# A change to a kernel

A Trainium2 kernel in raw Bass. Each change is traced through the code before it is run; then its result is given, and at the end why.

## The inputs

From the reference program:

~~~python
D_MODEL = 1024
BATCH = 1
SEQ = 128
DEPTH = 2
DEC_BATCH = 1
DEC_SEQ = 256
PAST_LEN = 128
GRID_W = 64
HEAD_DIM = 64
MIX_WIDTH = D_MODEL
GROUP_WIDTH = MIX_WIDTH // 4
ATTN_HEADS = GROUP_WIDTH // HEAD_DIM
ATTN_KV_HEADS = ATTN_HEADS // 2
ATTN_GROUP = ATTN_HEADS // ATTN_KV_HEADS
NA_HEADS = GROUP_WIDTH // HEAD_DIM
NA_KH = 8
NA_KW = 16
FOURIER_HEADS = 4
FOURIER_HEAD_W = GROUP_WIDTH // FOURIER_HEADS
POOL_WINDOWS = (2, 4, 8, 16)
POOL_GROUP_W = GROUP_WIDTH // len(POOL_WINDOWS)
Q_BLOCK = 128
ROPE_THETA = 10000.0
ATTN_SCALE = HEAD_DIM ** -0.5
PEER_HEADS = 8
PEER_N_KEYS = 128
PEER_N_EXPERTS = PEER_N_KEYS * PEER_N_KEYS
PEER_KEY_DIM = 256
PEER_TOPK = 16
PEER_CHUNK = 128
ALPHA = (2 * DEPTH) ** 0.25
BETA = (8 * DEPTH) ** -0.25
LN_EPS = 1e-6
RMS_EPS = 1e-6
ADA_CHUNKS = 6
A_Q_W = ATTN_HEADS * HEAD_DIM
A_KV_W = ATTN_KV_HEADS * HEAD_DIM
IN_SPLITS = (A_Q_W, A_KV_W, A_KV_W, GROUP_WIDTH, GROUP_WIDTH, GROUP_WIDTH, GROUP_WIDTH, GROUP_WIDTH)
~~~

The reference program's inputs, by name, type and shape:

~~~text
x_prompt: float32 [1, 128, 1024]
x_sample: float32 [1, 256, 1024]
cache_attn_k: float32 [1, 2, 128, 2, 64]
cache_attn_v: float32 [1, 2, 128, 2, 64]
cache_na_k: float32 [1, 2, 128, 4, 64]
cache_na_v: float32 [1, 2, 128, 4, 64]
c: float32 [1, 1024]
c_ctx: float32 [1024]
w_ada: float32 [2, 1024, 6144]
b_ada: float32 [2, 6144]
w_in: float32 [2, 1024, 1792]
q_norm_g: float32 [2, 64]
k_norm_g: float32 [2, 64]
w_fourier: float32 [2, 256, 256]
na_bias: float32 [2, 4, 15, 31]
w_pool: float32 [2, 4, 64, 64]
pool_scale: float32 [2, 256]
w_out: float32 [2, 1024, 1024]
ln1_g: float32 [2, 1024]
ln1_b: float32 [2, 1024]
ln2_g: float32 [2, 1024]
ln2_b: float32 [2, 1024]
peer_wq: float32 [2, 1024, 2048]
peer_k1: float32 [2, 128, 128]
peer_k2: float32 [2, 128, 128]
peer_u: float32 [2, 16384, 1024]
peer_v: float32 [2, 16384, 1024]
~~~

## The kernel

This version passes the check below. Parts that the changes do not touch are left out, as marked.

~~~python
from contextlib import ExitStack
import concourse.bass as bass
from concourse import mybir
F32 = mybir.dt.float32
U32 = mybir.dt.uint32
ALU = mybir.AluOpType
ACT = mybir.ActivationFunctionType
AX_X = mybir.AxisListType.X
P = 128
D = 1024
KC = D // P
DEPTH = 2
HD = 64
GRID_W = 64
NA_KH = 8
NA_KW = 16
NB = 3
T = NB * P
KEYS = 3 * P
HEADS = 8
TOPK = 16
PICKS = HEADS * TOPK
N_KEYS = 128
EXPERTS = N_KEYS * N_KEYS
ALPHA = (2 * DEPTH) ** 0.25
EPS = 1e-6
WT = 256
RING = 3
SLOTS = 4
GROUP = 4
DIAGS = 8
LOW = -3.0e38
ADA_T, IN_T, OUT_T, Q_T = 24, 7, 4, 8
BIASES, SMALLS, CACHES = 2, 13, 20
PARTS = [(0, 8), (8, 12), (12, 20), (20, 24)]
SH1, SC1, G1, SH2, SC2, G2 = (KC * i for i in range(6))
T_AQ, T_AKV, T_FX, T_NQ, T_NK, T_NV, T_PX = range(7)
CHAINS = [[0], [1, 2]]
STAGES = [(l, c) for l in range(DEPTH) for c in range(2)]
TURNS = DEPTH * NB
TOTAL = TURNS * PICKS
BASE = [0, PICKS, 3 * PICKS, 4 * PICKS, 6 * PICKS]
SIDES = 12
DOT_AHEAD = 6
WEIGHT_AHEAD = 2
START = [-1000, BASE[0], BASE[1] + 134, BASE[2] + 3]
PITCH = [2, 2, 3, 2]
def ada_at(l, i):
    if l == 0:
        return START[0] - 40 + 5 * i if i < PARTS[0][1] else START[0] + 6 + 3 * (i - PARTS[0][1])
    return BASE[1] + 6 + 5 * i
def col_count(l, i):
    return l * (ADA_T + 1) + i + 1 + (i >= PARTS[0][1])
class Plan:
    def __init__(self, s):
# ... lines 56 to 60 left out
        self.units = 5 * self.nb + 4
        self.lo, self.hi = self.bs[0] * P, (self.bs[-1] + 1) * P
        self.width = self.nb * P
        self.norm = START[s]
# ... lines 65 to 72 left out
    def unit(self, j, i):
        return sum(2 if t in (T_NQ, T_NK) else self.nb for t in range(j)) + i
PLANS = [Plan(s) for s in range(len(STAGES))]
def late_at(s, h):
    return BASE[s] + max(0, 16 * h - 22)
def projs_before(s):
    return sum(PLANS[i].units + SIDES for i in range(s))
def outs_before(s):
    return sum(OUT_T * PLANS[i].nb for i in range(s))
LN_LOADS = [(-1000, 0, 1, [0, 1]),
# ... lines 83 to 87 left out
LN_LAST = [e[3][-1] for e in LN_LOADS[:-1]]
def turn_of(l, b):
    return l * NB + b
def stream(b):
    return 0 if b == 0 else 1
def tile_at(tile):
    kind, s, j = tile
    if kind == "ada":
        return ada_at(s, j), 0
    p = PLANS[s]
    return (p.proj + p.pitch * p.unit(j, 0) if kind == "in" else p.out + p.pitch * p.nb * j), 1
TILES = sorted([("ada", l, j) for l in range(DEPTH) for j in range(ADA_T)]
               + [(kind, s, j) for s in range(len(STAGES)) for kind, n in (("in", IN_T), ("out", OUT_T)) for j in range(n)],
               key=tile_at)
class Steps:
    def __init__(self, eng):
        self.eng, self.taken, self.given = eng, {}, {}
    def take(self, sem, n=1, unit=1):
        k = self.taken[sem.name] = self.taken.get(sem.name, 0) + n
        self.eng.wait_ge(sem, k * unit)
    def free(self, sem, depth):
        k = self.taken[sem.name] = self.taken.get(sem.name, 0) + 1
        if k > depth:
            self.eng.wait_ge(sem, k - depth)
    def give(self, ins, sem):
        self.given[sem.name] = self.given.get(sem.name, 0) + 1
        ins.then_inc(sem, 1)
    def step(self, ins, sem):
        self.give(ins, sem)
        self.eng.wait_ge(sem, self.given[sem.name])
class Beside:
    def __init__(self, *programs):
        self.programs = [[p, next(p, None)] for p in programs]
    def until(self, t):
        while True:
            due = [e for e in self.programs if e[1] is not None and e[1] <= t]
            if not due:
                return
            first = min(due, key=lambda e: e[1])
            first[1] = next(first[0], None)
def program(nc, ins, outs):
    with ExitStack() as ctx:
        def sb(name, shape, dt=F32):
            return ctx.enter_context(nc.sbuf_tensor(name, shape, dt))
        def sem(name):
            return ctx.enter_context(nc.semaphore(name))
        ps = ctx.enter_context(nc.psum_tensor("ps", [P, 8, 512], F32))
        ps_y = ps[:, 0:2, :].rearrange("p a n -> p (a n)")
        ps_turn = ps[:, 2:4, :].rearrange("p a n -> p (a n)")
        ps_sc = [ps[:, 2 + i, :] for i in range(2)]
        ps_proj = [ps[:, 4 + i, :] for i in range(2)]
        ps_q = ps[:, 6, :]
        ps_pt = ps[:, 7, 0:3 * P]
        ps_o = ps[:, 7, 3 * P:4 * P]
        ps_rows = [[ps[:, i, :] for i in range(2)], ps_proj]
        ps_cols = [ps[:, 6, 0:146], ps[:, 7, 0:146]]
        x = sb("x", [P, NB, D])
        hT = sb("hT", [P, KC, T])
        mixT = hT
        h2 = sb("h2", [P, NB, D])
        xhat = h2
        ring = sb("ring", [P, RING, KC, WT])
        q_tile = sb("q_tile", [P, KC, WT])
        ada_row = sb("ada_row", [2, 2, WT])
        ada_raw = sb("ada_raw", [P, 146])
        p_scale = ada_raw[:, 144:146]
        ada = sb("ada", [P, 6 * KC, 2])
        gate = sb("gate", [P, 2, D])
        ln_g = sb("ln_g", [P, D])
        ln_b = sb("ln_b", [P, D])
        stats = sb("stats", [P, NB, 2, 6])
        mv = sb("mv", [P, NB, 2])
        rstd = sb("rstd", [P, NB])
        stats_y = sb("stats_y", [P, 2, 6])
        mv_y = sb("mv_y", [P, 2])
        rstd_y = sb("rstd_y", [P, 1])
        eps = sb("eps", [P, 1])
        ident = sb("ident", [P, P])
        silu_c = sb("silu_c", [P, 2, KC])
        dftL = sb("dftL", [P, 2, 2, 2 * P])
        dftP = sb("dftP", [P, 2, P])
        dftC = sb("dftC", [P, 2, P])
        poolL = sb("poolL", [P, 4, 2, 2 * P])
        poolP = sb("poolP", [P, 4, P])
        rope = sb("rope", [P, 2, 2, HD])
        na_mask = sb("na_mask", [P, 2, 2 * P])
        iota16 = sb("iota16", [P, TOPK])
        b_row = sb("b_row", [6 * KC + 2, P])
# ... lines 176 to 180 left out
        k12 = sb("k12", [P, 2, P])
        k12T = sb("k12T", [P, 2, P])
        qk = sb("qk", [P, 2, 6, HD])
        av = sb("av", [P, 3, P])
# ... lines 185 to 193 left out
        soft = sb("soft", [P, 2, 2, KEYS])
        prob, probT = soft[:, 0], soft[:, 1]
        sq = soft[:, 0].rearrange("p s n -> p (s n)").rearrange("p (b h d) -> p b h d", b=2, h=6)
        product = soft[:].rearrange("p a s n -> p (a s n)")[:, 0:D]
        crow = soft[0:2 * KC, 1, 0, 0:P]
        rot = sb("rot", [P, 6, HD])
        mixed = rot[:].rearrange("p h d -> p (h d)")[:, 0:WT]
        nmax = sb("nmax", [P, 2])
        psums = sb("psums", [P, 2])
        qT = sb("qT", [P, 2, 4 * P])
        best = sb("best", [P, NB, 2, HEADS, TOPK])
        best_i = sb("best_i", [P, NB, 2, HEADS, TOPK], U32)
        scr = sb("scr", [P, 4, P])
        cand = sb("cand", [P, TOPK * TOPK])
        cand2 = sb("cand2", [P, TOPK * TOPK])
        same = sb("same", [P, 2, TOPK, TOPK])
        pos = sb("pos", [P, TOPK], U32)
        pos_ij = sb("pos_ij", [P, 2, TOPK], U32)
        pos_f = sb("pos_f", [P, 2, TOPK])
# ... lines 213 to 226 left out
        q_tile_in = sem("q_tile_in")
        consts_in = sem("consts_in")
        x_in = [sem(f"x_in{i}") for i in range(2)]
        tables_in = [sem(f"tables_in{i}") for i in range(2)]
        bias_in = [sem(f"bias_in{l}") for l in range(DEPTH)]
        cache_in = [sem(f"cache_in{l}") for l in range(DEPTH)]
        small_in = [sem(f"small_in{l}") for l in range(DEPTH)]
        small_used = sem("small_used")
        ln_in = sem("ln_in")
        ln_used = sem("ln_used")
        iota_ready = sem("iota_ready")
        silu_ready = sem("silu_ready")
        row_done = sem("row_done")
        row_copied = sem("row_copied")
        col_done = sem("col_done")
        col_copied = sem("col_copied")
        ada_ready = sem("ada_ready")
        bias_ready = sem("bias_ready")
        var_ready = sem("var_ready")
        std_ready = sem("std_ready")
        var_y_ready = sem("var_y_ready")
        std_y_ready = sem("std_y_ready")
        turn_ready = sem("turn_ready")
        turn_free = sem("turn_free")
        proj_ready = sem("proj_ready")
        proj_free = sem("proj_free")
# ... lines 253 to 276 left out
        qT_ready = sem("qT_ready")
# ... lines 278 to 297 left out
        def side_at(s, kind, n):
            b = PLANS[s].bs[0]
            nb = PLANS[s].nb
            flat = h2[:, b:b + nb, :].rearrange("p b d -> p (b d)")
            if kind == "fx":
                return flat[:, n * 2 * P:(n + 1) * 2 * P]
            if kind == "px":
                return flat[:, (nb + n) * 2 * P:(nb + n + 1) * 2 * P]
            return flat[:, nb * 4 * P + n * nb * P:nb * 4 * P + (n + 1) * nb * P]
        def load_small(eng, l):
            def load(dst, src, s):
                eng.dma_start(dst, src).then_inc(s, 16)
            load(b_row[0:6 * KC, :], ins["b_ada"][l].rearrange("(k p) -> k p", p=P), bias_in[l])
            load(b_row[6 * KC:6 * KC + 2, :], ins["pool_scale"][l].rearrange("(c p) -> c p", p=P), bias_in[l])
            for h in range(6):
                g = ins["q_norm_g" if h < 4 else "k_norm_g"][l:l + 1, :]
                load(qk_g[:, h, :], g.to_broadcast([P, HD]), small_in[l])
            load(k12[:, 0, :], ins["peer_k1"][l], small_in[l])
            load(k12[:, 1, :], ins["peer_k2"][l], small_in[l])
            load(wf[:], ins["w_fourier"][l].rearrange("(c p) n -> p c n", p=P), small_in[l])
            for g in range(4):
                load(wp[64 * (g % 2):64 * (g % 2) + 64, g // 2, :], ins["w_pool"][l, g], small_in[l])
        def load_caches(eng, l):
            def load(dst, src):
                eng.dma_start(dst, src).then_inc(cache_in[l], 16)
            load(cache_k[:, 0:P], ins["cache_attn_k"][0, l].rearrange("t h d -> t (h d)"))
            load(cache_k[:, P:3 * P], ins["cache_na_k"][0, l].rearrange("t h d -> t (h d)"))
            load(av[:, 2, :], ins["cache_attn_v"][0, l].rearrange("t h d -> t (h d)"))
            load(nv[:, 2, :], ins["cache_na_v"][0, l].rearrange("t h d -> t (h d)"))
            for r in range(4):
                for h in range(4):
                    load(na_b[64 * (r % 2):64 * (r % 2) + 64, r // 2, h, :].rearrange("p (a b) -> p a b", a=4),
                         ins["na_bias_slid"][l, h, :, NA_KH - 1 - r:NA_KH + 3 - r, :])
        @block.sync
        def _(sp):
            for n, (kind, s, j) in enumerate(TILES):
                if n >= RING:
                    was, ws, wj = TILES[n - RING]
                    if was == "ada":
                        sp.wait_ge(row_done, ws * ADA_T + wj + 1)
                    elif was == "in":
                        sp.wait_ge(proj_ready, projs_before(ws) + PLANS[ws].unit(wj + 1, 0))
                    else:
                        sp.wait_ge(mo_ready, outs_before(ws) + (wj + 1) * PLANS[ws].nb)
                if kind == "ada" and s == 1 and j == 0:
                    sp.wait_ge(small_used, 1)
                    load_small(sp, 1)
                    load_caches(sp, 1)
                l = s if kind == "ada" else STAGES[s][0]
                sp.dma_start(ring[:, n % RING], w_view[kind][l][:, :, j * WT:(j + 1) * WT]).then_inc(w_landed[n % RING], 16)
        @block.gpsimd
        def _(pool):
            nc.gpsimd.memset(eps[:], EPS)
            nc.gpsimd.iota(iota16[:], [[1, TOPK]], base=0, channel_multiplier=0,
                           allow_small_or_imprecise_dtypes=True).then_inc(iota_ready, 1)
            load_small(pool, 0)
            for t, name in ((dftP, "const_dft_prompt"), (dftC, "const_dft_channel"), (poolP, "const_pool_prompt")):
                pool.dma_start(t[:], ins[name]).then_inc(tables_in[0], 16)
            pool.wait_ge(row_done, PARTS[0][1])
            load_caches(pool, 0)
            for t, name in ((rope, "const_rope"), (na_mask, "const_na_mask"), (dftL, "const_dft_latent"),
                            (poolL, "const_pool_latent")):
                pool.dma_start(t[:], ins[name]).then_inc(tables_in[1], 16)
            def gather_u(n):
                turn, k = n // PICKS, n % PICKS
                if k % TOPK == 0:
                    pool.wait_ge(idx_ready[turn % 2], turn // 2 * HEADS + k // TOPK + 1)
                if n >= SLOTS:
                    pool.wait_ge(u_free, n - SLOTS + 1)
                nc.gpsimd.indirect_dma_start(u_rows[:, n % SLOTS, :], None, table_u,
                                             bass.IndirectOffsetOnAxis(idx[:, turn % NB, k:k + 1], 0)).then_inc(u_landed[n % SLOTS], 16)
            def gather_v(n):
                turn, k = n // PICKS, n % PICKS
                if n >= SLOTS:
                    pool.wait_ge(v_free, n - SLOTS + 1)
                nc.gpsimd.indirect_dma_start(v_rows[:, n % SLOTS, :], None, table_v,
                                             bass.IndirectOffsetOnAxis(idx[:, turn % NB, k:k + 1], 0)).then_inc(v_landed[n % SLOTS], 16)
            for n in range(TOTAL + SLOTS):
                if n < TOTAL:
                    gather_u(n)
                if n >= SLOTS:
                    gather_v(n - SLOTS)
        @block.scalar
        def _(act):
            st = Steps(act)
            def load(dst, src, s):
                act.dma_start(dst, src).then_inc(s, 16)
            def load_ln(l, which):
                load(ln_g[:], ins[f"ln{which}_g"][l:l + 1, :].to_broadcast([P, D]), ln_in)
                load(ln_b[:], ins[f"ln{which}_b"][l:l + 1, :].to_broadcast([P, D]), ln_in)
            def load_q(l, h):
                load(q_tile[:], w_view["q"][l][:, :, h * WT:(h + 1) * WT], q_tile_in)
            load(ident[:], ins["const_ident"], consts_in)
            load(crow[0:KC, :], ins["c_ctx"].rearrange("(k p) -> k p", p=P), consts_in)
            load(crow[KC:2 * KC, :], ins["c"][0].rearrange("(k p) -> k p", p=P), consts_in)
            load(x[:, 0, :], ins["x_prompt"][0], x_in[0])
            st.take(turn_ready)
            st.step(nc.scalar.activation(silu_c[:], ps_turn[:, 0:2 * KC].rearrange("p (s k) -> p s k", s=2),
                                         ACT.Silu), turn_free)
            act.sem_inc(silu_ready, 1)
            def modulation(l):
                for p, (lo, hi) in enumerate(PARTS):
                    for i in range(lo, hi):
                        yield ada_at(l, i) + 1
                        act.wait_ge(row_done, l * ADA_T + i + 1)
                        if i >= 2:
                            act.wait_ge(col_done, col_count(l, i - 2))
                        st.give(nc.scalar.copy(ada_row[:, i % 2, :], ps_rows[l][i % 2][0:2, 0:WT]), row_copied)
                    yield ada_at(l, hi - 1) + 4
                    act.wait_ge(col_done, col_count(l, hi - 1) + (p == 0))
                    if p == 0:
                        nc.scalar.copy(ada_raw[:, 96:146], ps_cols[l][:, 96:146])
                    nc.scalar.copy(ada_raw[:, 4 * lo:4 * hi], ps_cols[l][:, 4 * lo:4 * hi]).then_inc(col_copied, 1)
                    if l == 0 and p == 0:
                        load_ln(0, 1)
                        load_q(0, 0)
                        load(x[:, 1:3, :], ins["x_sample"][0].rearrange("(b p) d -> p b d", p=P), x_in[1])
            def roots(s):
                T_ = PLANS[s]
                def root(t_, scale=1.0):
                    st.take(var_ready)
                    st.give(nc.scalar.activation(t_, t_, ACT.Sqrt, bias=eps[:], scale=scale), std_ready)
                for i, b in enumerate(T_.bs):
                    yield T_.norm + 3 * i
# ... lines 422 to 428 left out
            def roots_y():
                for turn in range(TURNS):
                    yield (turn + 1) * PICKS + 2
                    st.take(var_y_ready)
                    st.give(nc.scalar.activation(rstd_y[:], rstd_y[:], ACT.Sqrt, bias=eps[:]), std_y_ready)
            def gates(s):
                st.take(turn_ready)
                st.step(nc.scalar.copy(gate[:, s, :], ps_turn), turn_free)
                act.sem_inc(gate_ready, 1)
            def modulate(b, sh, sc):
                st.take(turn_ready)
                for k in range(KC):
                    ins_ = nc.scalar.activation(hT[:, k, b * P:(b + 1) * P], ps_turn[:, k * P:(k + 1) * P], ACT.Identity,
                                                bias=ada[:, sh + k, stream(b):stream(b) + 1],
                                                scale=ada[:, sc + k, stream(b):stream(b) + 1])
                st.step(ins_, turn_free)
                act.sem_inc(hT_ready, 1)
            def query(s, h):
                w = PLANS[s].width
                st.take(q_ready)
                st.step(nc.scalar.copy(qT[:, h % 2, 0:2 * w], ps_q[:, 0:2 * w]), qT_ready)
                if h + 1 < HEADS:
                    load_q(PLANS[s].l, h + 1)
                elif s + 1 < len(STAGES):
                    load_q(PLANS[s + 1].l, 0)
            def weights_exp(b, h):
                st.take(gexp_in)
                st.give(nc.scalar.activation(gw[:, b, h], gw[:, b, h], ACT.Exp), gexp_out)
            def mixer(s):
                T_ = PLANS[s]
                l, c, bs, nb, w = T_.l, T_.c, T_.bs, T_.nb, T_.width
                J = len(T_.jobs)
                jobs_before = sum(len(PLANS[i].jobs) for i in range(s))
# ... lines 462 to 466 left out
                def evacuate(*pairs, scale=1.0):
                    st.take(proj_ready)
                    src = ps_proj[st.taken["proj_ready"] % 2 ^ 1]
                    for dst, lo, hi in pairs:
                        part_ = src[:, lo:hi]
                        if len(dst.shape) == 4:
                            part_ = part_.rearrange("p (k g d) -> p k g d", k=2, g=2)
                        ins_ = nc.scalar.activation(dst, part_, ACT.Copy, scale=scale)
                    st.step(ins_, proj_free)
                    act.sem_inc(in_ready, 1)
# ... lines 477 to 535 left out
                def exponent(n):
                    b, m, h = T_.jobs[n]
                    keys = P if c == 0 else KEYS
                    st.take(nmax_ready)
                    if n >= 2:
                        act.wait_ge(pt_ready, jobs_before + n - 1)
                    st.step(nc.scalar.activation(prob[:, n % 2, 0:keys], ps_sc[n % 2][:, 0:keys], ACT.Exp, bias=nmax[:, n % 2:n % 2 + 1],
                                                 accum_out=psums[:, n % 2:n % 2 + 1]), exp_ready)
                def copy_t(n):
                    keys = P if c == 0 else KEYS
                    st.take(pt_ready)
                    if n >= 2:
                        act.wait_ge(o_ready, jobs_before + n - 1)
                    st.step(nc.scalar.copy(probT[:, n % 2, 0:keys], ps_pt[:, 0:keys]), probT_ready)
                def head_out(n):
                    b, m, h = T_.jobs[n]
                    act.wait_ge(o_ready, jobs_before + n + 1)
                    st.step(nc.scalar.copy(mixT[:, (4 if m else 0) + h // 2, b * P:(b + 1) * P], ps_o), o_free)
# ... lines 554 to 581 left out
            def late(s):
                for h in range(1, HEADS):
                    yield late_at(s, h) + 3
                    query(s, h)
                    yield late_at(s, h) + 10
                    weights_exp(PLANS[s].bs[0], h)
            def second(s):
                yield BASE[s] + 111
                weights_exp(PLANS[s].bs[1], slice(0, HEADS))
            def norms():
                for n, (at_, l, which, users) in enumerate(LN_LOADS[1:]):
                    yield at_
                    act.wait_ge(ln_used, n + 1)
                    load_ln(l, which)
            def results():
                for turn in range(TURNS - NB, TURNS):
                    yield (turn + 1) * PICKS + 6
                    b = turn % NB
                    act.wait_ge(x_ready, turn + 1)
                    dst = outs[0][0] if b == 0 else outs[1][0, (b - 1) * P:b * P, :]
                    act.dma_start(dst, x[:, b, :]).then_inc(stored, 16)
            def weigh(g):
                act.wait_ge(u_free, (g + 1) * GROUP)
                nc.scalar.activation(gelu[:, g % 2, :], dots[:, g % 2, :], ACT.Gelu).then_inc(gelu_ready, 1)
                act.wait_ge(weight_ready, g + 1)
                for m in range(GROUP):
                    n = g * GROUP + m
                    if n >= DIAGS:
                        act.wait_ge(v_free, n - DIAGS + 1)
                    nc.scalar.activation(diag[:, n % DIAGS, :], ident[:], ACT.Copy,
                                         scale=weight[:, g % 2, m:m + 1]).then_inc(diag_ready, 1)
# ... lines 613 to 624 left out
        def _(dve):
            st = Steps(dve)
            V = nc.vector
            def step(ins_):
                st.step(ins_, dve_step)
            def spread(b, stats_, mv_, rstd_, ready):
                for half in range(2):
                    ins_ = V.bn_stats(stats_[:, half, :], x[:, b, half * 512:(half + 1) * 512])
                step(ins_)
                step(V.bn_aggr(mv_, stats_.rearrange("p a b -> p (a b)")))
                st.give(V.tensor_copy(rstd_, mv_[:, 1:2]), ready)
            def normalize(dst, b, mv_, rstd_, ready):
                st.take(ready)
                step(V.reciprocal(rstd_, rstd_))
                return V.tensor_scalar(dst, x[:, b, :], mv_[:, 0:1], rstd_, ALU.subtract, ALU.mult)
            def modulation(l):
                for p, (lo, hi) in enumerate(PARTS):
                    yield ada_at(l, hi - 1) + 5
                    dve.wait_ge(col_copied, len(PARTS) * l + p + 1)
                    step(V.tensor_tensor(ada[:, 2 * lo:2 * hi, :], ada_raw[:, 4 * lo:4 * hi].rearrange("p (c s) -> p c s", s=2),
                                         ada_raw[:, 96 + 2 * lo:96 + 2 * hi].unsqueeze(2).to_broadcast([P, 2 * (hi - lo), 2]), ALU.add))
                    for sc in (SC1, SC2):
                        if 2 * lo <= sc < 2 * hi:
                            step(V.tensor_scalar(ada[:, sc:sc + KC, :], ada[:, sc:sc + KC, :], 1.0, None, ALU.add))
                    dve.sem_inc(ada_ready, 1)
# ... lines 650 to 675 left out
            def best_eight(s, h):
                st.take(top_ready)
                sides = [(2 * i + half, b, half, ps_q[:, (2 * i + half) * P:(2 * i + half + 1) * P])
                         for i, b in enumerate(PLANS[s].bs) for half in range(2)]
                for i, b, half, scores in sides:
                    ins_ = V.max(best[:, b, half, h, 0:8], scores)
                step(ins_)
                for i, b, half, scores in sides:
                    V.max_index(best_i[:, b, half, h, 0:8], best[:, b, half, h, 0:8], scores)
                    ins_ = V.match_replace(scr[:, i, :], best[:, b, half, h, 0:8], scores, LOW)
                st.step(ins_, top_free)
            def next_eight(s, h):
                sides = [(2 * i + half, b, half) for i, b in enumerate(PLANS[s].bs) for half in range(2)]
                for i, b, half in sides:
                    ins_ = V.max(best[:, b, half, h, 8:16], scr[:, i, :])
                step(ins_)
                for i, b, half in sides:
                    ins_ = V.max_index(best_i[:, b, half, h, 8:16], best[:, b, half, h, 8:16], scr[:, i, :])
                step(ins_)
            def shares(b, h):
                st.take(gexp_out)
                n = h.stop - h.start
                step(V.tensor_reduce(gsum[:, h], gw[:, b, h], AX_X, ALU.add))
                step(V.reciprocal(gsum[:, h], gsum[:, h]))
                step(V.tensor_tensor(gw[:, b, h], gw[:, b, h],
                                     gsum[:, h].unsqueeze(2).to_broadcast([P, n, TOPK]), ALU.mult))
            def mixer(s):
                T_ = PLANS[s]
                l, c, bs, nb, w = T_.l, T_.c, T_.bs, T_.nb, T_.width
                J = len(T_.jobs)
                ins_before = sum(PLANS[i].units for i in range(s))
                for i, b in enumerate(bs):
                    yield T_.norm + 3 * i
                    if s < 2:
                        dve.wait_ge(x_in[s], 16)
                    spread(b, stats[:, b], mv[:, b], rstd[:, b:b + 1], var_ready)
                    yield T_.norm + 3 * i + 1
                    st.step(normalize(xhat[:, b, :], b, mv[:, b], rstd[:, b:b + 1], std_ready), xhat_ready)
                if c == 1:
                    for qb in range(2):
                        yield T_.proj + qb
                        if qb == 0:
                            dve.wait_ge(cache_in[l], 16 * CACHES)
                            dve.wait_ge(tables_in[1], 16 * 4)
                        st.step(V.tensor_tensor(na_b[:, qb], na_b[:, qb], na_mask[:, qb, :].unsqueeze(1).to_broadcast([P, 4, 2 * P]),
                                                ALU.add), bias_ready)
                yield T_.qk
                dve.wait_ge(in_ready, ins_before + T_.unit(T_FX, 0))
                step(V.tensor_tensor(sq[:, 0:nb], qk[:, 0:nb], qk[:, 0:nb], ALU.mult))
                yield T_.qk + 1
# ... lines 726 to 731 left out
                if c == 0:
                    dve.wait_ge(small_in[l], 16 * SMALLS)
                ins_ = V.tensor_tensor(qk[:, 0:nb], qk[:, 0:nb], qk_g[:].unsqueeze(1).to_broadcast([P, nb, 6, HD]), ALU.mult)
                if c == 0:
# ... lines 736 to 751 left out
                def maximum(n):
                    keys = P if c == 0 else KEYS
                    st.take(s_ready)
                    st.step(V.tensor_reduce(nmax[:, n % 2:n % 2 + 1], ps_sc[n % 2][:, 0:keys], AX_X, ALU.max, negate=True), nmax_ready)
                def divide(n):
                    keys = P if c == 0 else KEYS
                    st.take(exp_ready)
                    step(V.reciprocal(psums[:, n % 2:n % 2 + 1], psums[:, n % 2:n % 2 + 1]))
                    st.step(V.tensor_scalar(prob[:, n % 2, 0:keys], prob[:, n % 2, 0:keys], psums[:, n % 2:n % 2 + 1], None,
                                            ALU.mult), prob_ready)
# ... lines 762 to 768 left out
                for j in range(OUT_T):
                    for b in bs:
                        yield T_.out + T_.pitch * v + 1
                        if v == 0:
                            st.take(gate_ready)
                            if c == 0:
                                dve.wait_ge(k_out_done, 32 * (l + 1))
                        cc = slice(j * WT, (j + 1) * WT)
                        st.take(mo_ready)
# ... lines 778 to 780 left out
                for i, b in enumerate(bs):
# ... lines 782 to 785 left out
                    if i == 0:
                        dve.wait_ge(ln_in, 32 * (1 + [n for n, e in enumerate(LN_LOADS) if s in e[3]][0]))
                    step(normalize(x[:, b, :], b, m_, r_, std_ready))
                    step(V.tensor_tensor(x[:, b, :], x[:, b, :], ln_g[:], ALU.mult))
# ... lines 790 to 809 left out
            def late(s):
                T_ = PLANS[s]
                for h in range(1, HEADS):
                    at_ = late_at(s, h)
                    yield at_ + 5
                    best_eight(s, h)
                    yield at_ + 6
                    next_eight(s, h)
                    parts = pick(T_.l, T_.bs[0], h, True)
                    for i in range(3):
                        yield at_ + 7 + i
                        next(parts, None)
                    yield at_ + 11
                    shares(T_.bs[0], slice(h, h + 1))
            def second(s):
                T_ = PLANS[s]
                for h in range(HEADS):
                    parts = pick(T_.l, T_.bs[1], h, h == HEADS - 1)
                    for i in range(3):
                        yield BASE[s] + 52 + 8 * h + i
                        next(parts, None)
                yield BASE[s] + 112
                shares(T_.bs[1], slice(0, HEADS))
            def update(turn):
                l, b = turn // NB, turn % NB
                at_ = (turn + 1) * PICKS
                yield at_
                dve.wait_ge(v_free, at_)
                st.step(V.tensor_tensor(product, ps_y, gate[:, stream(b), :], ALU.mult), y_free)
                yield at_ + 1
                step(V.scalar_tensor_tensor(x[:, b, :], x[:, b, :], ALPHA, product, ALU.mult, ALU.add))
                if b != 1:
                    dve.sem_inc(gate_used, 1)
                yield at_ + 2
                spread(b, stats_y[:], mv_y[:], rstd_y[:], var_y_ready)
                yield at_ + 3
                dve.wait_ge(ln_in, 32 * (1 + [n for n, e in enumerate(LN_LOADS) if ("y", turn) in e[3]][0]))
                step(normalize(x[:, b, :], b, mv_y[:], rstd_y[:], std_y_ready))
                step(V.tensor_tensor(x[:, b, :], x[:, b, :], ln_g[:], ALU.mult))
                yield at_ + 4
                st.step(V.tensor_tensor(x[:, b, :], x[:, b, :], ln_b[:], ALU.add), x_ready)
                if ("y", turn) in LN_LAST:
                    dve.sem_inc(ln_used, 1)
            def dot(n):
                turn = n // PICKS
                g = n // GROUP
                dve.wait_ge(u_landed[n % SLOTS], 16 * (n // SLOTS + 1))
                V.tensor_tensor_reduce(out=u_rows[:, n % SLOTS, :], in0=u_rows[:, n % SLOTS, :], in1=h2[:, turn % NB, :], scale=1.0,
                                       scalar=0.0, op0=ALU.mult, op1=ALU.add,
                                       accum_out=dots[:, g % 2, n % GROUP:n % GROUP + 1]).then_inc(u_free, 1)
            def weigh(g):
                b = g * GROUP // PICKS % NB
                k = g * GROUP % PICKS
                dve.wait_ge(gelu_ready, g + 1)
                V.tensor_tensor(weight[:, g % 2, :], gelu[:, g % 2, :],
                                gw[:, b].rearrange("p h k -> p (h k)")[:, k:k + GROUP], ALU.mult).then_inc(weight_ready, 1)
            dve.wait_ge(iota_ready, 1)
            beside = Beside(*[update(t) for t in range(TURNS)], modulation(0), modulation(1), *[mixer(s) for s in range(4)],
                            *[late(s) for s in range(4)], second(1), second(3))
            beside.until(-1 - DOT_AHEAD)
            for t in range(-DOT_AHEAD, TOTAL):
                if t + DOT_AHEAD < TOTAL:
                    dot(t + DOT_AHEAD)
                if (t + WEIGHT_AHEAD) % GROUP == 0 and 0 <= t + WEIGHT_AHEAD < TOTAL:
                    weigh((t + WEIGHT_AHEAD) // GROUP)
                beside.until(t)
            beside.until(TOTAL + PICKS)
        @block.tensor
        def _(pe):
            st = Steps(pe)
            M = nc.tensor
            tiles = [0]
            def weights(kind, s, j):
                n = tiles[0]
                tiles[0] += 1
                assert TILES[n] == (kind, s, j)
                pe.wait_ge(w_landed[n % RING], 16 * (n // RING + 1))
                return ring[:, n % RING]
            def proj():
                k = st.taken.get("proj_free", 0)
                st.free(proj_free, 2)
                return ps_proj[k % 2]
            def turn_in():
                st.free(turn_free, 1)
            def transposes(b):
                turn_in()
                for k in range(KC):
                    ins_ = M.transpose(ps_turn[:, k * P:(k + 1) * P], xhat[:, b, k * P:(k + 1) * P], ident[:])
                st.give(ins_, turn_ready)
            def gates(g, s):
                turn_in()
                for k in range(KC):
                    ins_ = M.matmul(ps_turn[:, k * P:(k + 1) * P], ada[:, g + k, s:s + 1].to_broadcast([P, P]), ident[:],
                                    start=True, stop=True)
                st.give(ins_, turn_ready)
            def modulation(l):
                def columns(i):
                    pe.wait_ge(row_copied, l * ADA_T + i + 1)
                    for m in range(2):
                        ins_ = M.matmul(ps_cols[l][:, 4 * i + 2 * m:4 * i + 2 * m + 2], ada_row[:, i % 2, m * P:(m + 1) * P], ident[0:2, 0:2],
                                        start=True, stop=True)
                    ins_.then_inc(col_done, 1)
                for p, (lo, hi) in enumerate(PARTS):
                    for i in range(lo, hi):
                        yield ada_at(l, i)
                        if i == 0 and l > 0:
                            pe.wait_ge(proj_free, st.given["proj_ready"])
                            pe.wait_ge(o_free, st.given["o_ready"] // 2)
                        if i >= 2:
                            pe.wait_ge(row_copied, l * ADA_T + i - 1)
                        w = weights("ada", l, i)
                        for k in range(KC):
                            ins_ = M.matmul(ps_rows[l][i % 2][0:2, 0:WT], silu_c[:, :, k], w[:, k, :], start=(k == 0), stop=(k == KC - 1))
                        ins_.then_inc(row_done, 1)
                        if i > lo:
                            yield ada_at(l, i) + 1
                            if i == lo + 1 and p > 0:
                                pe.wait_ge(col_copied, len(PARTS) * l + p)
                            columns(i - 1)
                    yield ada_at(l, hi - 1) + 3
                    columns(hi - 1)
                    if p == 0:
                        pe.wait_ge(bias_in[l], 16 * BIASES)
                        M.transpose(ps_cols[l][:, 96:146], b_row[:], ident[0:6 * KC + 2, 0:6 * KC + 2]).then_inc(col_done, 1)
            def query(s, h, half):
                T_ = PLANS[s]
                if half == 0:
                    pe.wait_ge(q_tile_in, 16 * (s * HEADS + h + 1))
                    st.free(top_free, 0) if st.given.get("top_ready", 0) else None
                for k in range(KC):
                    ins_ = M.matmul(ps_q[:, half * T_.width:(half + 1) * T_.width], q_tile[:, k, half * P:(half + 1) * P],
                                    hT[:, k, T_.lo:T_.hi], start=(k == 0), stop=(k == KC - 1))
                if half == 1:
                    st.give(ins_, q_ready)
            def key_scores(s, h):
                T_ = PLANS[s]
                st.take(qT_ready)
                for i in range(T_.nb):
                    for half in range(2):
                        ins_ = M.matmul(ps_q[:, (2 * i + half) * P:(2 * i + half + 1) * P],
                                        qT[:, h % 2, half * T_.width + i * P:half * T_.width + (i + 1) * P], k12T[:, half, :],
                                        start=True, stop=True)
                st.give(ins_, top_ready)
            def mixer(s):
                T_ = PLANS[s]
                l, c, bs, nb, w = T_.l, T_.c, T_.bs, T_.nb, T_.width
                J = len(T_.jobs)
                jobs_before = sum(len(PLANS[i].jobs) for i in range(s))
                ins_before = sum(PLANS[i].units for i in range(s))
                for i, b in enumerate(bs):
# ... lines 960 to 965 left out
                for j in range(IN_T):
                    for i in range(2 if j in (T_NQ, T_NK) else nb):
                        yield T_.proj + T_.pitch * u
                        if u == 0 and l > 0:
                            pe.wait_ge(row_copied, (l + 1) * ADA_T)
                        u += 1
                        if i == 0:
# ... lines 973 to 976 left out
                        if j in (T_NQ, T_NK):
                            for k in range(KC):
                                ins_ = M.matmul(to[:, 0:w], wt[:, k, i * P:(i + 1) * P], hT[:, k, T_.lo:T_.hi],
                                                start=(k == 0), stop=(k == KC - 1))
                        else:
# ... lines 982 to 1003 left out
                for i in range(nb):
# ... lines 1005 to 1012 left out
                    st.give(M.transpose(ps_turn[:, 2 * P:3 * P], qk[:, i, 4:6, :].rearrange("p h d -> p (h d)"), ident[:]), turn_ready)
                def positions(out, lo, src, by):
                    if c == 0:
                        return M.matmul(out[lo:lo + src(0).shape[1], 0:P], src(0), by[0], start=True, stop=True)
                    for k in range(2):
                        ins_ = M.matmul(out[lo:lo + src(k).shape[1], 0:2 * P], src(k), by[1][:, k, :], start=(k == 0), stop=(k == 1))
                    return ins_
# ... lines 1020 to 1042 left out
                def scores(n):
# ... lines 1044 to 1048 left out
                    if n == 0:
                        pe.wait_ge(att_in_ready, sum(1 + PLANS[i_].nb for i_ in range(s + 1)))
                        pe.wait_ge(turn_free, st.given["turn_ready"])
                    if n >= 2:
                        pe.wait_ge(exp_ready, jobs_before + n - 1)
# ... lines 1054 to 1061 left out
                def turn_probs(n):
                    st.take(prob_ready)
                    if n >= 1:
                        pe.wait_ge(probT_ready, jobs_before + n)
                    for k in range(nb + c):
                        ins_ = M.transpose(ps_pt[:, k * P:(k + 1) * P], prob[:, n % 2, k * P:(k + 1) * P], ident[:])
                    st.give(ins_, pt_ready)
                def values(n):
                    b, m, h = T_.jobs[n]
                    st.take(probT_ready)
                    if n % 2 == 0:
                        st.free(o_free, 1)
                    lo = 64 * (h % 2)
                    v = nv[:, :, h * HD:(h + 1) * HD] if m else av[:, :, (h // 2) * HD:(h // 2 + 1) * HD]
                    nk = nb + c
                    for k in range(nk):
                        ins_ = M.matmul(ps_o[lo:lo + 64, :], v[:, k, :], probT[:, n % 2, k * P:(k + 1) * P],
                                        start=(k == 0), stop=(k == nk - 1))
                    st.give(ins_, o_ready)
# ... lines 1081 to 1131 left out
            def late(s):
                for h in range(1, HEADS):
                    yield late_at(s, h)
                    query(s, h, 0)
                    yield late_at(s, h) + 2
                    query(s, h, 1)
                    yield late_at(s, h) + 4
                    key_scores(s, h)
            def add(n):
                turn = n // PICKS
                if n == 0:
                    pe.wait_ge(row_copied, ADA_T)
                if n % PICKS == 0 and turn > 0:
                    pe.wait_ge(y_free, turn)
                pe.wait_ge(diag_ready, n + 1)
                pe.wait_ge(v_landed[n % SLOTS], 16 * (n // SLOTS + 1))
                for half in range(2):
                    ins_ = M.matmul(ps_y[:, half * 512:(half + 1) * 512], diag[:, n % DIAGS, :],
                                    v_rows[:, n % SLOTS, half * 512:(half + 1) * 512], start=(n % PICKS == 0), stop=True,
                                    skip_group_check=True)
                ins_.then_inc(v_free, 1)
            pe.wait_ge(consts_in, 16 * 3)
            turn_in()
            st.give(M.transpose(ps_turn[:, 0:2 * KC], crow, ident[0:2 * KC, 0:2 * KC]), turn_ready)
            pe.wait_ge(silu_ready, 1)
            beside = Beside(modulation(0), modulation(1), *[mixer(s) for s in range(4)], *[late(s) for s in range(4)])
            beside.until(-1)
            for t in range(TOTAL):
                add(t)
                beside.until(t)
_INS = ["x_prompt", "x_sample", "cache_attn_k", "cache_attn_v", "cache_na_k", "cache_na_v", "c", "c_ctx", "w_ada", "b_ada",
        "w_in", "q_norm_g", "k_norm_g", "w_fourier", "w_pool", "pool_scale", "w_out", "ln1_g", "ln1_b",
        "ln2_g", "ln2_b", "peer_wq", "peer_k1", "peer_k2", "peer_u", "peer_v"]
_OUTS = [(1, 128, 1024), (1, 256, 1024), (1, 2, 128, 2, 64), (1, 2, 128, 2, 64), (1, 2, 128, 4, 64), (1, 2, 128, 4, 64)]
def constants():
    import numpy as np
    def dft(n):
        a = 2 * np.pi * (np.outer(np.arange(n), np.arange(n)) % n) / n
        return np.cos(a), np.sin(a)
# ... lines 1171 to 1177 left out
    def pool(n):
        m = np.zeros((4, n, n))
        for g, w in enumerate((2, 4, 8, 16)):
            for t in range(n):
                lo, hi = np.clip([t - w // 2, t - w // 2 + w], 0, n)
                m[g, lo:hi, t] = 1.0 / (hi - lo)
                m[g, t, t] -= 1.0
        return m
# ... lines 1186 to 1196 left out
    col = np.arange(2 * P) % GRID_W
# ... lines 1198 to 1201 left out
def slide(table):
    import numpy as np
    off = GRID_W - NA_KW
    wide = np.pad(table, ((0, 0), (0, 0), (0, 0), (off, off)))
    return np.stack([wide[..., GRID_W - 1 - qc:2 * GRID_W - 1 - qc] for qc in range(GRID_W)], axis=2)
def kernel(**inputs):
# ... lines 1208 to 1214 left out
    for name, a in [(n, inputs[n]) for n in _INS] + laid_out + list(constants().items()):
        a = _np.ascontiguousarray(a)
        arrays[f"in_{name}_dram"] = a
        args[name] = nc.dram_tensor(f"in_{name}_dram", a.shape, _mybir.dt.from_np(a.dtype), kind="ExternalInput").ap()
    outs = [nc.dram_tensor(f"out_{i}_dram", shape, _mybir.dt.float32, kind="ExternalOutput").ap()
# ... lines 1220 to 1224 left out
~~~

## The check

Each version is built for the chip and then run in the instruction-level simulator with its race detector on. The run must end, and the outputs must be finite and agree with the reference within bounds. A version can fail by a data race, a semaphore race, a deadlock, NaN or inf, wrong values, a read of memory that it has not written, or a refusal by the build. The simulator fills memory that was never written with NaN and refuses most reads of bytes that still belong to an earlier tile.

## Change 1, to the kernel above

~~~diff
--- before.py
+++ after.py
@@ -27,6 +27,7 @@
 WT = 256
 RING = 3
 SLOTS = 4
+COLS = 4
 GROUP = 4
 DIAGS = 8
 LOW = -3.0e38
@@ -148,7 +149,8 @@
         xhat = h2
         ring = sb("ring", [P, RING, KC, WT])
         q_tile = sb("q_tile", [P, KC, WT])
-        ada_row = sb("ada_row", [2, 2, WT])
+        ada_row = sb("ada_row", [P, 2, WT])
+        add_groups = sb("add_groups", [P, 2])
         ada_raw = sb("ada_raw", [P, 146])
         p_scale = ada_raw[:, 144:146]
         ada = sb("ada", [P, 6 * KC, 2])
@@ -163,7 +165,7 @@
         rstd_y = sb("rstd_y", [P, 1])
         eps = sb("eps", [P, 1])
         ident = sb("ident", [P, P])
-        silu_c = sb("silu_c", [P, 2, KC])
+        silu_c = sb("silu_c", [P, KC, P // COLS])
         dftL = sb("dftL", [P, 2, 2, 2 * P])
         dftP = sb("dftP", [P, 2, P])
         dftC = sb("dftC", [P, 2, P])
@@ -200,7 +202,7 @@
         mixed = rot[:].rearrange("p h d -> p (h d)")[:, 0:WT]
         nmax = sb("nmax", [P, 2])
         psums = sb("psums", [P, 2])
-        qT = sb("qT", [P, 2, 4 * P])
+        qT = sb("qT", [P, 4 * P])
         best = sb("best", [P, NB, 2, HEADS, TOPK])
         best_i = sb("best_i", [P, NB, 2, HEADS, TOPK], U32)
         scr = sb("scr", [P, 4, P])
@@ -235,7 +237,9 @@
         ln_in = sem("ln_in")
         ln_used = sem("ln_used")
         iota_ready = sem("iota_ready")
+        silu_zero = sem("silu_zero")
         silu_ready = sem("silu_ready")
+        groups_ready = sem("groups_ready")
         row_done = sem("row_done")
         row_copied = sem("row_copied")
         col_done = sem("col_done")
@@ -348,6 +352,7 @@
         @block.gpsimd
         def _(pool):
             nc.gpsimd.memset(eps[:], EPS)
+            nc.gpsimd.memset(silu_c[:], 0.0).then_inc(silu_zero, 1)
             nc.gpsimd.iota(iota16[:], [[1, TOPK]], base=0, channel_multiplier=0,
                            allow_small_or_imprecise_dtypes=True).then_inc(iota_ready, 1)
             load_small(pool, 0)
@@ -392,8 +397,9 @@
             load(crow[KC:2 * KC, :], ins["c"][0].rearrange("(k p) -> k p", p=P), consts_in)
             load(x[:, 0, :], ins["x_prompt"][0], x_in[0])
             st.take(turn_ready)
-            st.step(nc.scalar.activation(silu_c[:], ps_turn[:, 0:2 * KC].rearrange("p (s k) -> p s k", s=2),
-                                         ACT.Silu), turn_free)
+            act.wait_ge(silu_zero, 1)
+            st.step(nc.scalar.activation(silu_c[:, :, 0:2].rearrange("p k s -> p s k"),
+                                         ps_turn[:, 0:2 * KC].rearrange("p (s k) -> p s k", s=2), ACT.Silu), turn_free)
             act.sem_inc(silu_ready, 1)
             def modulation(l):
                 for p, (lo, hi) in enumerate(PARTS):
@@ -402,7 +408,7 @@
                         act.wait_ge(row_done, l * ADA_T + i + 1)
                         if i >= 2:
                             act.wait_ge(col_done, col_count(l, i - 2))
-                        st.give(nc.scalar.copy(ada_row[:, i % 2, :], ps_rows[l][i % 2][0:2, 0:WT]), row_copied)
+                        st.give(nc.scalar.copy(ada_row[:, i % 2, :], ps_rows[l][i % 2][:, 0:WT]), row_copied)
                     yield ada_at(l, hi - 1) + 4
                     act.wait_ge(col_done, col_count(l, hi - 1) + (p == 0))
                     if p == 0:
@@ -446,7 +452,7 @@
             def query(s, h):
                 w = PLANS[s].width
                 st.take(q_ready)
-                st.step(nc.scalar.copy(qT[:, h % 2, 0:2 * w], ps_q[:, 0:2 * w]), qT_ready)
+                st.step(nc.scalar.copy(qT[:, 0:2 * w], ps_q[:, 0:2 * w]), qT_ready)
                 if h + 1 < HEADS:
                     load_q(PLANS[s].l, h + 1)
                 elif s + 1 < len(STAGES):
@@ -864,6 +870,9 @@
                 V.tensor_tensor(weight[:, g % 2, :], gelu[:, g % 2, :],
                                 gw[:, b].rearrange("p h k -> p (h k)")[:, k:k + GROUP], ALU.mult).then_inc(weight_ready, 1)
             dve.wait_ge(iota_ready, 1)
+            dve.wait_ge(consts_in, 16 * 3)
+            V.tensor_reduce(add_groups[:], ident[:].rearrange("p (g c) -> p c g", g=COLS)[:, 0:2, :],
+                            AX_X, ALU.add).then_inc(groups_ready, 1)
             beside = Beside(*[update(t) for t in range(TURNS)], modulation(0), modulation(1), *[mixer(s) for s in range(4)],
                             *[late(s) for s in range(4)], second(1), second(3))
             beside.until(-1 - DOT_AHEAD)
@@ -906,7 +915,7 @@
                 def columns(i):
                     pe.wait_ge(row_copied, l * ADA_T + i + 1)
                     for m in range(2):
-                        ins_ = M.matmul(ps_cols[l][:, 4 * i + 2 * m:4 * i + 2 * m + 2], ada_row[:, i % 2, m * P:(m + 1) * P], ident[0:2, 0:2],
+                        ins_ = M.matmul(ps_cols[l][:, 4 * i + 2 * m:4 * i + 2 * m + 2], ada_row[:, i % 2, m * P:(m + 1) * P], add_groups[:],
                                         start=True, stop=True)
                     ins_.then_inc(col_done, 1)
                 for p, (lo, hi) in enumerate(PARTS):
@@ -919,7 +928,9 @@
                             pe.wait_ge(row_copied, l * ADA_T + i - 1)
                         w = weights("ada", l, i)
                         for k in range(KC):
-                            ins_ = M.matmul(ps_rows[l][i % 2][0:2, 0:WT], silu_c[:, :, k], w[:, k, :], start=(k == 0), stop=(k == KC - 1))
+                            col = P // COLS * (k % COLS)
+                            ins_ = M.matmul(ps_rows[l][i % 2][col:col + P // COLS, 0:WT], silu_c[:, k, :], w[:, k, :],
+                                            start=(k < COLS), stop=(k >= KC - COLS), tile_position=(0, col))
                         ins_.then_inc(row_done, 1)
                         if i > lo:
                             yield ada_at(l, i) + 1
@@ -947,7 +958,7 @@
                 for i in range(T_.nb):
                     for half in range(2):
                         ins_ = M.matmul(ps_q[:, (2 * i + half) * P:(2 * i + half + 1) * P],
-                                        qT[:, h % 2, half * T_.width + i * P:half * T_.width + (i + 1) * P], k12T[:, half, :],
+                                        qT[:, half * T_.width + i * P:half * T_.width + (i + 1) * P], k12T[:, half, :],
                                         start=True, stop=True)
                 st.give(ins_, top_ready)
             def mixer(s):
@@ -1154,6 +1165,7 @@
             turn_in()
             st.give(M.transpose(ps_turn[:, 0:2 * KC], crow, ident[0:2 * KC, 0:2 * KC]), turn_ready)
             pe.wait_ge(silu_ready, 1)
+            pe.wait_ge(groups_ready, 1)
             beside = Beside(modulation(0), modulation(1), *[mixer(s) for s in range(4)], *[late(s) for s in range(4)])
             beside.until(-1)
             for t in range(TOTAL):
~~~

### Trace

1. The hunks in order.
 - `COLS = 4`, so P // COLS = 32.
 - `ada_row` becomes [P, 2, 256] and `add_groups` [P, 2] is new.
 - `silu_c` becomes [P, 8, 32].
 - `qT` loses its two-way buffer and becomes [P, 512].
 - Semaphores `silu_zero` and `groups_ready` are new.
 - Pool zeroes `silu_c` after the `eps` memset and before the iota.
 - ACT waits `silu_zero` and writes columns 0:2 of each k.
 - The ACT row copy takes all 128 partitions of `ps_rows` (banks 0 and 1, or 4 and 5).
 - `query` writes the single `qT`.
 - DVE waits `consts_in` and reduces `ident` into `add_groups`.
 - `columns` contracts 128 rows against `add_groups`.
 - The row matmuls use four column tiles with `tile_position=(0, col)`.
 - `key_scores` reads the single `qT`.
 - PE waits `groups_ready`.

2. Space. Per partition, `silu_c` goes from 64 to 1024 bytes, `add_groups` adds 8, and `qT` falls from 4096 to 2048. `ada_row` already reserved 2048 bytes on every partition. The net is a fall of 1080 bytes before padding, so space is not a threat.

3. Who writes `silu_c` before PE reads it? `memset(silu_c[:], 0.0).then_inc(silu_zero, 1)` covers all 256 columns. ACT does `act.wait_ge(silu_zero, 1)`, then writes `silu_c[:, :, 0:2]` viewed as [P, 2, 8] from a [P, 2, 8] PSUM view. Element (s, k) lands at k*32 + s. `st.step` waits for `turn_free`, and only then does `act.sem_inc(silu_ready, 1)` run. PE waits `silu_ready`, so both the zeros and the values are complete. The memset precedes all Pool waits, so it cannot be held back.

4. Does the new memset disturb `eps` or `iota_ready`? The three Pool instructions write disjoint buffers, and the iota still carries the only increment of `iota_ready`. Each Q7 core takes its own partitions in order, and the iota's increment needs all eight cores, so the earlier writes are behind it. DVE waits on that before it gives `var_ready`, which leads ACT to `eps`.

5. `add_groups`. `ident` viewed "p (g c) -> p c g" with g=4 has c=32. The slice 0:2 gives [P, 2, 4] with steps 1 and 32, and the reduction over the last axis gives [P, 2], which matches the output. Entry (p, c) is 1 when p % 32 == c. For p=0, 32, 64, 96 column 0 is 1; for p=1, 33, 65, 97 column 1 is 1; the rest are 0. The operands are fp32 in SBUF on VectorE, which is legal. The read follows `dve.wait_ge(consts_in, 16 * 3)`, whose three loads (`ident` and two of `crow`) open ACT's queue.

6. Can the new waits form a cycle? DVE needs iota and three DMAs, none of which depends on PE. PE issues its first transpose, waits `silu_ready` (ACT after Pool), then `groups_ready` (DVE). ACT's silu step needs `turn_ready` from the transpose, issued before both waits. No cycle exists. Each new semaphore has one increment and its waits ask for 1.

7. Row matmuls by hand.
 - For k=0, col=0, output partitions 0:32, start True, stop False.
 - For k=1, 2, 3, col=32, 64, 96, start True.
 - For k=4, col=0, start False, stop True.
 - For k=7, col=96, stop True.

 The stationary operand `silu_c[:, k, :]` is [128, 32], the moving one [128, 256], and the output [32, 256], so the shapes agree. The tile position equals row start 0 and the output's start partition, as the Trainium skill's TensorE page asks.

8. Does the start of k=1 clear the bits of k=0 in the same bank? The Trainium skill's PSUM page puts the zero region at one bank by the quadrants written. Each group writes exactly one full quadrant, so k=1 clears quadrant 1 only and k=4 finds quadrant 0's bits set. Each quadrant sums two chunks: (0,4), (1,5), (2,6), (3,7). All eight chunks are counted once.

9. Do four tiles in one bank collide? They are column tiles, which may share a bank on disjoint partitions; unordered writes from different row tiles of one tiling mode into one bank and quadrant may not. All have row tile 0. One increment on k=7 stands for the eight: the Trainium skill's TensorE page states that matmuls finish in program order. Thus `row_done` still permits SP to refill the ring slot and ACT to read all quadrants.

10. The ACT copy reads `ps_rows[l][i % 2][:, 0:WT]`, all 128 partitions. The four outputs cover 0:128, with zeros at rows where p % 32 ≥ 2 because those stationary columns are zero. No unwritten word enters. For i=0 the copy follows row_done ≥ 1; for i=12 in layer 0, row_done ≥ 13; for i=23, 24. PE rewrites a bank for i=2 only after row_copied ≥ 1, and for i=23 after 22, meaning tile 21 has left it.

11. `columns(i)`: the stationary operand is `ada_row[:, i % 2, m*P:(m+1)*P]` [128, 128], the moving one `add_groups` [128, 2], the output [128, 2]. Result (n, s) is the sum over the four groups of row 32g+s, equal to the former full sum. Reuse of `ada_row` for i ≥ 2 stays behind `act.wait_ge(col_done, col_count(l, i - 2))`. At i=2, layer 0, that is 1, the increment of columns(0). At i=10, PARTS[0] gives 8+1+1=10, which counts nine columns and the bias transpose.

12. Do wider writes hit something previously safe? Layer 0 uses banks 0 and 1, which `ps_y` takes over after `pe.wait_ge(row_copied, ADA_T)`. Layer 1 uses banks 4 and 5: at i=0 PE waits for all `proj_free` so far, and stage 2's first projection waits `row_copied` 48. Row tiles run at 134 to 249, while START[2] is 262. The schedule of stage 1's output units is partly left out; in the printed lines every user of `ps_proj` goes through `proj()` or this handover.

13. Single `qT`: can ACT overwrite head h-1 while PE still reads it? On PE, `key_scores(s, h-1)` precedes `query(s, h)`: late heads 1, 2, 3 start at BASE+0, 10, 26 and their scores fall at 4, 14, 30. `query` half 0 also waits `top_free` for every `top_ready` given, so DVE has consumed the scores. ACT's `st.take(q_ready)` then follows the last matmul of `query(s, h)`, which finishes after the earlier reads. For h=7, scores at BASE+94 are the last of the stage. The order also holds between stages through the same `top_free` wait. The head 0 calls are in lines left out, but they share `ps_q` and thus the same chain.

14. `qT` ranges: width 256 uses 0:512 of 512 and `half * 256 + i * 128 + 128` ends at 512. For width 128 the range is 0:256. Both fit, and writer and reader use identical offsets.

15. Weighing: no fault appears. The riskiest new access is the set of interleaved accumulation groups in one bank, closed by `[col:col + P // COLS, 0:WT]` with `start=(k < COLS)`, one quadrant per group. Next is the single `qT`, closed by `st.take(q_ready)` behind PE order. What remains is whether the builder accepts four open groups in one bank, on which the Trainium skill does not say; the hardware rules allow them. The forecast is that the version passes.

Verdict before the run: it passes the check (chance of passing: 88 in 100).

### Result

The version passed the check. It also gave the right result on a Trainium2 chip.

## Why change 1 passed

A near version deadlocked:

~~~text
DeadlockException: Deadlock detected!
simulate(): machine quiescent with 8 timeline(s) still parked — deadlock:
  Core 0: PE waits for ACT, ACT waits for PE.
  Core 0: PE is stuck at I-15353 (EventSemaphore, just before kernel.py:932): row_copied (Sem123) is 2 and must be >= 3. ACT I-6518 (TensorCopy, kernel.py:411) would add 1, but ACT is stuck at it; 45 more instructions would add to it.
  Core 0: ACT is stuck at I-6518 (TensorCopy, kernel.py:411): col_done (Sem124) is 0 and must be >= 1. PE I-15394 (Matmult, kernel.py:918) would add 1, but comes 37 instructions after I-15353, where PE is stuck; 9 more instructions would add to it.
[cut]
~~~

From that version to this one:

~~~diff
--- before.py
+++ after.py
@@ -929,7 +929,7 @@
                         w = weights("ada", l, i)
                         for k in range(KC):
-                            lo = P // COLS * (k % COLS)
-                            ins_ = M.matmul(ps_rows[l][i % 2][lo:lo + P // COLS, 0:WT], silu_c[:, k, :], w[:, k, :],
-                                            start=(k < COLS), stop=(k >= KC - COLS), tile_position=(0, lo))
+                            col = P // COLS * (k % COLS)
+                            ins_ = M.matmul(ps_rows[l][i % 2][col:col + P // COLS, 0:WT], silu_c[:, k, :], w[:, k, :],
+                                            start=(k < COLS), stop=(k >= KC - COLS), tile_position=(0, col))
                         ins_.then_inc(row_done, 1)
                         if i > lo:
~~~

The easiest break is a Python name. `modulation` on PE unpacks `for p, (lo, hi) in enumerate(PARTS):` and later tests `if i > lo:` and `if i == lo + 1 and p > 0:`. The new matmul loop needs an offset, and this version calls it `col = P // COLS * (k % COLS)`, which leaves `lo` intact.

The near version named it `lo`. After k=7 it held 32 * 3 = 96, so `if i > lo:` was false for every tile and `columns(i - 1)` was never issued; only `columns(hi - 1)` and the bias transpose remained. ACT copied tiles 0 and 1. For tile 2 it needs `col_count(0, 0)` = 1, matching the message's col_done 0, "must be >= 1". PE ran tiles 2 and 3, then at i=4 waited for row_copied i - 1 = 3, matching I-15353. The increment that ACT needs comes 37 instructions later. Four `columns(hi - 1)` and one transpose per layer, over two layers, make 10, which is the message's 1 plus "9 more". The rule comes from the code; the message confirms it.

The interleaved groups hold separately: each writes one whole quadrant, the PSUM page's unit for clearing bits.

The trace in hindsight. The forecast was right. Step 8 decided the hardware side: each start clears one quadrant of the bank only. The trace never checked whether the offset's name collides with the part bound `lo`, though step 7 unrolled that very loop; that is the risk the near version shows. Step 11 counted nine columns and the transpose at i=10 correctly, but took for granted that `if i > lo:` still issues eight of them. The result settles step 15's doubt whether the builder accepts four open groups in one bank. Steps 12 and 13 rest partly on left-out lines, for the other `ps_proj` users and the head 0 calls; the pass, on simulator and chip, shows no failure there.

To carry over. When a change adds a local name inside a Python loop that emits instructions, look for later tests on the same name in the enclosing loops, and recount the increments those tests guard against the waits on them.
